# A change to a kernel

A Trainium2 kernel in raw Bass. Each change is traced through the code before it is run; then its result is given, and at the end why.

## The inputs

From the reference program:

~~~python
D_MODEL = 1024
BATCH = 1
SEQ = 512
DEPTH = 2
CHUNK = 64
N_META = 16
Q_BLOCK = 128
HEAD_DIM = 64
DIFF_WIDTH = D_MODEL // 2
FOX_WIDTH = D_MODEL - DIFF_WIDTH
DIFF_HEADS = DIFF_WIDTH // (2 * HEAD_DIM)
FOX_HEADS = FOX_WIDTH // HEAD_DIM
ROT_DIM = HEAD_DIM // 4
ROPE_THETA = 500000.0
RMS_EPS = 1e-6
SUBLN_EPS = 1e-5
COL_SIZES = (DIFF_WIDTH, DIFF_WIDTH, DIFF_WIDTH, DIFF_WIDTH,
             FOX_WIDTH, FOX_WIDTH, FOX_WIDTH, FOX_HEADS, FOX_WIDTH)
D_IN = 4 * DIFF_WIDTH + 4 * FOX_WIDTH + FOX_HEADS
DEPTH_2 = 1
MEM_LEN = 256
NSA_HEADS = 8
NSA_KV_HEADS = 2
NSA_GROUP = NSA_HEADS // NSA_KV_HEADS
SB_HEADS = 8
MIX_WIDTH = (NSA_HEADS + SB_HEADS) * HEAD_DIM
CMP_LEN = 32
CMP_STRIDE = 16
CMP_HIDDEN = 256
SEL_BLOCK = 64
SEL_TOPK = 16
WINDOW = 512
ROT_DIM_2 = HEAD_DIM // 4
MEM_HEADS = 4
D_FF = 2816
NORM_EPS = 1e-6
NEG = -1e30
FORCE_SCORE = 1e4
KV_W = NSA_KV_HEADS * HEAD_DIM
IN_COLS = sum(IN_SPLITS)
_drawn_inputs = setup_inputs
def setup_inputs(seed=0):
    out = dict(first_inputs(seed))
    for name, value in second_inputs(seed + 1).items():
        if name != "x":
            out[name + "_2"] = value
    return out
def setup_inputs(seed=0):
    import zlib
    import numpy as np
    out = dict(_drawn_inputs(seed))
    spreads = {}
    factors = {'forget_bias': 3.593,
     'subln_gain': 5.716,
     'nsa_q_norm_2': 8.0,
     'nsa_kc_norm_2': 8.0,
     'nsa_ks_norm_2': 8.0,
     'nsa_kw_norm_2': 8.0,
     'cmp_pos_k_2': 8.0,
     'cmp_pos_v_2': 3.254,
     'mem_x_norm_2': 8.0,
     'mem_kv_norm_2': 8.0,
     'mem_q_norm_2': 8.0,
     'mem_k_norm_2': 8.0,
     'ffn2_norm_2': 3.24}
    for name, (base, spread) in spreads.items():
        noise = np.random.default_rng([zlib.crc32(name.encode()), seed]).standard_normal(out[name].shape)
        drawn = base * np.exp(spread * noise) if base else spread * noise
        out[name] = __import__('jax').numpy.asarray(drawn.astype(out[name].dtype))
    for name, factor in factors.items():
        out[name] = (out[name] * factor).astype(out[name].dtype)
    return out
~~~

## The kernel

This version passes the check below. Parts that the changes do not touch are left out, as marked.

~~~python
import math
from contextlib import ExitStack
import numpy as np
import concourse.bass as bass
from concourse import mybir
F32 = mybir.dt.float32
F32R = mybir.dt.float32r
I32 = mybir.dt.int32
ALU = mybir.AluOpType
ACT = mybir.ActivationFunctionType
AX = mybir.AxisListType
D = 1024
T = 512
M = 16
L = M + T
KT = 8
# ... lines 17 to 20 left out
def chunk_sizes():
# ... lines 22 to 27 left out
    s += [1024] * 2 + [1024, -1024] * 8 + [1024] * 2 + [1056] * 6 + [1024] * 4
    s += [1024] * 8
    s += [1024] * 6 + [1024] * 2
    s += ffn
# ... lines 32 to 38 stand in the diff
    _n += _w
NCONST = _n
NC0 = CONST["mean"][0]
NC1 = CONST["strictT"][0]
PARAM = {}
_n = 0
for _name, _w in [("g_norm0", 8), ("g_norm1", 8), ("g_final", 8), ("g_ffn1", 8), ("g_mix", 8),
                  ("g_memx", 8), ("g_memkv", 8), ("g_ffn2", 8), ("g_sub0", 1), ("g_sub1", 1),
                  ("g_q", 1), ("g_kc", 1), ("g_ks", 1), ("g_kw", 1), ("g_mq", 1), ("g_mk", 1),
                  ("fb0", 8), ("fb1", 8), ("lam0", 2), ("lam1", 2), ("pe_k", 16), ("pe_v", 16),
                  ("w2k", 256), ("w2v", 128)]:
    PARAM[_name] = (_n, _n + _w)
    _n += _w
NPARAM = _n
class Queue:
    def __init__(self, sem):
        self.sem, self.n, self.items = sem, 0, []
    def last(self):
        return (self.sem, self.n) if self.n else None
    def __call__(self, fn, *waits, alone=True, signal=True):
        w = list(waits)
        if alone:
            w.append(self.last())
        if signal:
            self.n += 1
        self.items.append((w, fn, signal))
        return (self.sem, self.n)
    def emit(self, eng):
        seen = {}
        for waits, fn, signal in self.items:
            need = {}
            flat = list(waits)
            while flat:
                t = flat.pop()
                if t is None:
                    continue
                if isinstance(t, list):
# ... lines 76 to 86 left out
class Ring:
    def __init__(self, count):
        self.rel = [[] for _ in range(count)]
        self.held = [False] * count
        self.age = list(range(count))
        self.now = count
    def take(self, n=1):
        spans = [k for k in range(len(self.rel) - n + 1) if not any(self.held[k:k + n])]
        k = min(spans, key=lambda k: max(self.age[k:k + n]))
        for i in range(k, k + n):
            self.held[i] = True
        return k, [t for r in self.rel[k:k + n] for t in r]
    def free(self, k, n, *toks):
        for i in range(k, k + n):
            self.rel[i], self.held[i], self.age[i] = list(toks), False, self.now
        self.now += 1
def program(nc, wstream, xT, memT, pos, const, param, out):
# ... lines 104 to 107 left out
    for s in sizes:
        offs.append(offs[-1] + 128 * s)
    ctx = ExitStack()
    with ctx:
        def sem(name):
            return ctx.enter_context(nc.semaphore(name))
        def sb(name, shape, dt=F32, at=None):
            return (at or ctx).enter_context(nc.sbuf_tensor(name, shape, dt))
# ... lines 116 to 120 left out
        h = sb("h", [128, KT, L])
        xh = sb("xh", [128, KT, L], F32R)
        xl = sb("xl", [128, KT, L], F32R)
        NRAW, NW = 2, 2
        raw = [sb(f"raw{i}", [128, CW]) for i in range(NRAW)]
        wh = [sb(f"wh{i}", [128, CW], F32R) for i in range(NW)]
# ... lines 127 to 135 stand in the diff
        small = sb("small", [128, 256])
        PS = ctx.enter_context(nc.psum_tensor("ps", [128, 8 * 512], F32))
        banks = Ring(8)
        span = {}
        class psum:
            @staticmethod
            def take(n=2):
                k, w = banks.take(n)
                span[k] = n
                return k, PS[:, 512 * k:512 * (k + n)], w
            @staticmethod
            def free(k, *toks):
                banks.free(k, span[k], *toks)
        def C(name, a=None, b=None):
            lo, hi = CONST[name]
            if lo >= NC1:
                return cst2[0][:, lo - NC1:hi - NC1] if a is None else cst2[0][:, lo - NC1 + a:lo - NC1 + b]
            return cst[:, lo - NC0:hi - NC0] if a is None else cst[:, lo - NC0 + a:lo - NC0 + b]
        def P_(name, a=None, b=None):
            lo, hi = PARAM[name]
            return par[:, lo:hi] if a is None else par[:, lo + a:lo + b]
        def load(name, dst, src, *waits):
            s = sem(name)
# ... lines 159 to 167 stand in the diff
        loaded, parts = {}, {}
        at = {"load": 0, "split": 0, "part": 0, "done": 0, "use": 0}
        rawheld = [False] * NRAW
        def load_chunk():
            c = at["load"]
# ... lines 173 to 175 left out
            at["load"] += 1
# ... lines 177 to 182 left out
        def load_ahead():
            while load_chunk():
                pass
        def split_chunk():
            c = at["split"]
            while c < len(sizes) and whole[c]:
                c += 1
            load_ahead()
            if c not in loaded or at["part"] - at["done"] >= NW:
                return False
            at["split"] = c + 1
            r, w, n = c % NRAW, at["part"] % NW, sizes[c]
            at["part"] += 1
            a = act(lambda e: e.activation(wh[w][:, 0:n], raw[r][:, 0:n], ACT.Copy),
                    loaded[c], wfree[w], alone=False)
            b = pool(lambda e: e.tensor_tensor(wl[w][:, 0:n], raw[r][:, 0:n],
                                               wh[w][:, 0:n].bitcast(F32), ALU.subtract),
# ... lines 200 to 205 left out
        def chunk():
            c = at["use"]
            at["use"] += 1
            while split_chunk():
# ... lines 210 to 225 left out
        def mm(out_, lhsT, rhs, start, stop, *waits, signal=False, onto=False):
            return pe(lambda e: e.matmul(out_, lhsT, rhs, start=start, stop=stop, skip_group_check=onto), *waits,
                      alone=False, signal=signal)
        def mm3(out_, ws, xs, start, stop, *waits, signal=False):
            mm(out_, ws[0], xs[0], start, False, *waits)
            mm(out_, ws[0], xs[1], False, False)
            return mm(out_, ws[1], xs[0], False, stop, signal=signal)
        def tr(out_, in_, *waits, signal=False):
            k = in_.shape[0]
            return pe(lambda e: e.transpose(out_, in_, ident[0:k, 0:k]), *waits,
                      alone=False, signal=signal)
        def copy_act(dst, src, *waits, scale=1.0, func=ACT.Copy, alone=True, **kw):
            return act(lambda e: e.activation(dst, src, func, scale=scale, **kw), *waits, alone=alone)
        def tt(q, dst, a, b, op, *waits, alone=True):
            return q(lambda e: e.tensor_tensor(dst, a, b, op), *waits, alone=alone)
        def stt(dst, a, s, b, op0, op1, *waits, alone=True):
            return dve(lambda e: e.scalar_tensor_tensor(dst, a, s, b, op0, op1), *waits, alone=alone)
        def ts(dst, a, s1, s2, op0, op1=ALU.bypass, *waits, q=None, alone=True):
            return (q or dve)(lambda e: e.tensor_scalar(dst, a, s1, s2, op0, op1), *waits, alone=alone)
        def vcopy(dst, src, *waits, alone=True):
            return dve(lambda e: e.tensor_copy(dst, src), *waits, alone=alone)
        def fill(dst, v, *waits, q=None, alone=True):
            return (q or dve)(lambda e: e.memset(dst, v), *waits, alone=alone)
# ... lines 249 to 252 left out
        def scan(dst, ones, src, *waits):
            return dve(lambda e: e.tensor_tensor_scan(dst, ones, src, 0.0, ALU.mult, ALU.subtract), *waits)
# ... lines 255 to 257 left out
        def phase():
            fence[0] = [pe.last(), dve.last(), act.last(), pool.last()]
            return fence[0]
        for k in range(8):
            span[k] = 1
# ... lines 263 to 269 stand in the diff
        rst_free = [None]
        sums = {}
        def square(k, src, *waits):
# ... lines 273 to 276 left out
            if k:
                t = tt(dve, acc, acc, sq, ALU.add, t, sums[k - 1], alone=False)
                s_free[k % 2] = [t]
            sums[k] = t
        def rstd(n, halves):
            acc = scratch[:, 2, 0:n]
            k, ps, w = psum.take(halves)
            o = ps[:, :].rearrange("p (a b) -> p a b", a=halves)[:, :, 0:n // halves]
            for i in range(halves):
                t = mm(o[:, i, :], C("mean"), acc[:, i * (n // halves):(i + 1) * (n // halves)],
                       True, True, w, sums[KT - 1], t_cst, signal=True)
            s_free[2] = [t]
            r = rst[:, 0:n]
            t = copy_act(r.rearrange("p (a b) -> p a b", a=halves), o, t, rst_free[0], func=ACT.Ln, bias=1e-6,
# ... lines 291 to 296 stand in the diff
            a = copy_act(dst_h, src, *waits, alone=False)
            b = tt(pool, dst_l, src, dst_h.bitcast(F32), ALU.subtract, a, *waits, alone=False)
            return a, b
# ... lines 300 to 313 stand in the diff
            halves = 2 if n > 512 else 1
            k_, ps, w = psum.take(halves)
            m = n // halves
            o = ps[:, :].rearrange("p (a b) -> p a b", a=halves)[:, :, 0:m]
            tok = None
            for i in range(halves):
                for k in range(nk):
                    a, b = c0 + i * m, c0 + (i + 1) * m
# ... lines 322 to 324 left out
        def feature(x_toks, n, c0, evac, xt=None):
            c, hh, ll, tw = chunk()
            def wt(part, k):
                return (hh, ll)[part][:, 128 * k:128 * k + 128]
            k_, o, tok = tile_feature(wt, xt or (xh, xl), x_toks, n, c0, tw)
# ... lines 330 to 332 left out
            if steps is not None:
                next(steps)
                pending.append(steps)
# ... lines 336 to 338 left out
        def token_tiles(x_toks, starts, ncols, evac, xt=None, between=None):
            xt = xt or (xh, xl)
            slots = [psum.take() for _ in range((len(starts) + 1) // 2)]
            toks = []
            for half in range(2):
                c, hh, ll, tw = chunk()
                for i, a in enumerate(starts):
# ... lines 346 to 352 left out
                    toks.append(tok)
                chunk_done(c, tok)
                advance()
                if between is not None:
                    between()
            for i in range(len(starts)):
                k_, ps, w = slots[i // 2]
                t = evac(i, ps[:, 512 * (i % 2):512 * (i % 2) + ncols], toks[len(starts) + i])
                if i % 2:
                    psum.free(k_, prev, t)
# ... lines 363 to 369 stand in the diff
            i = xb_k[0]
            halves = 2 if n > 512 else 1
            k_, ps, w = psum.take(halves)
            m = n // halves
            o = ps[:, :].rearrange("p (a b) -> p a b", a=halves)[:, :, 0:m]
            for j in range(halves):
                t = mm(o[:, j, :], C("rot"), src[:, j * m:(j + 1) * m], True, True, w, t_src, signal=True)
            a = tt(dve, t1b[:, 0, 0:n], src, cos, ALU.mult, t_src, *waits)
            v = t1b[:, 1, 0:n]
            b = tt(dve, v.rearrange("p (a b) -> p a b", a=halves), o,
                   sin.rearrange("p (a b) -> p a b", a=halves), ALU.mult, t)
            psum.free(k_, b)
            for (p0, p1), dst in dsts:
                c = tt(dve, dst, t1b[p0:p1, 0, 0:n], t1b[p0:p1, 1, 0:n], ALU.add)
# ... lines 384 to 394 left out
        osb, fin = tmpn, xb
        fin_free, osb_free = xb_free, tmp_free
        flip = [0]
        bufs = {}
        def attention_buffers(name, scope, start):
            bufs["P"] = sb("Pb" + name, [128, NP, L], at=scope)
            bufs["T"] = [sb(f"PT{name}{i}", [128, 640], at=scope) for i in range(NT)]
            bufs["Tr"] = Ring(NT)
            for k in range(NP):
                Pfree[k] = list(start)
            for k in range(NT):
                bufs["Tr"].free(k, 1, *start)
        def scores(q_lhsT, k_rhs, nkeys, meta, extra, mask, t_in):
            o0 = 112 if meta else 0
            n = nkeys
            k_, ps, w = psum.take(2 if o0 + n > 512 else 1)
            first = min(n, 512 - o0)
            spans = [(0, first)] + ([(first, n)] if n > first else [])
            for a, b in spans:
# ... lines 414 to 416 left out
                if extra is not None:
                    terms += [(extra[0], r, o) for r in extra[1](a, b)]
                if mask is not None and lastpart:
                    mw = mask.shape[1]
                    terms.append((identR[:, :], mask, ps[:, o0 + n - mw:o0 + n]))
                for i, (l_, r_, o_) in enumerate(terms):
                    t = mm(o_, l_, r_, i == 0, i == len(terms) - 1, w, t_in, t_cst, t_ident,
                           signal=(lastpart and i == len(terms) - 1))
            return k_, ps[:, o0:o0 + n], t
        def row_max(k_, S, t):
            c = nmk[0]
            nmk[0] = (c + 1) % 8
            return c, reduce(nm[:, c:c + 1], S, ALU.max, t, nm_free[c], alone=False, negate=True)
        def row_exp(k_, S, c, t_max, rs_ap, *waits):
            p = Pk[0]
            Pk[0] = (p + 1) % NP
            a = copy_act(bufs["P"][:, p, 0:S.shape[1]], S, t_max, Pfree[p], *waits, func=ACT.Exp,
# ... lines 434 to 437 left out
        def flip_pe(p, t, cols, src=None):
            k_, ps, w = psum.take((len(cols) + 3) // 4)
            src = bufs["P"][:, p, :] if src is None else src
            for j, (a, b) in enumerate(cols):
                t2 = tr(ps[0:b - a, 128 * j:128 * j + 128], src[:, a:b], w, t, t_ident, signal=(j == len(cols) - 1))
            if p is not None:
                Pfree[p] = [t2]
            return k_, ps, t2, 128 * len(cols)
        def flip_copy(k_, ps, t2, n, q):
            i, w2 = bufs["Tr"].take()
            buf = bufs["T"][i]
            if q is dve:
                t3 = vcopy(buf[:, 0:n], ps[:, 0:n], t2, w2, alone=False)
            else:
                t3 = copy_act(buf[:, 0:n], ps[:, 0:n], t2, w2, alone=False)
            psum.free(k_, t3)
            return i, buf, t3
# ... lines 455 to 461 stand in the diff
                nonlocal nxt
                while nxt < len(units) and nxt <= s + units[nxt]["ahead"]:
                    S[nxt] = units[nxt]["score"]()
                    nxt += 1
            more(-1)
            if 0 in S:
                mx[0] = row_max(*S[0])
            while s < len(units) or flips or pvs or later:
                got = None
                if s < len(units):
                    if s not in S:
                        more(s)
                        mx[s] = row_max(*S[s])
                    k_, S_, _ = S.pop(s)
                    c, t = mx.pop(s)
                    got = row_exp(k_, S_, c, t, units[s]["sum"], *units[s]["sum_waits"]())
                fl = [(f, flip_pe(f["p"], f["t"], f["blocks"])) for due, f in flips if due <= s]
                flips = [(due, f) for due, f in flips if due > s]
                more(s)
                for job, (i, buf, t3) in pvs:
                    tok = job["pv"](buf, t3)
                    flip_free(i, tok)
                    if job["end"] is not None:
                        later.append(job["end"](tok))
                if s + 1 in S:
                    mx[s + 1] = row_max(*S[s + 1])
                if s < len(units) and "start" in units[s]:
                    later.append(units[s]["start"]())
                if got is not None:
# ... lines 491 to 497 stand in the diff
            f = flip[0]
            flip[0] ^= 1
            w_ = 128 * ntile
            d = osb[0:nq, f, 0:w_]
            if scale_bc is not None:
                t = tt(dve, d.rearrange("p (a b) -> p a b", a=heads), o_ap.rearrange("p (a b) -> p a b", a=heads),
                       scale_bc, ALU.mult, t_o, osb_free[f])
# ... lines 505 to 510 left out
            k_, ps, w = psum.take(1)
            for j in range(ntile):
                t2 = tr(ps[:, 128 * j:128 * j + nq], d[:, 128 * j:128 * j + 128], w, t, signal=(j == ntile - 1))
            if d is not o_ap:
# ... lines 515 to 519 left out
            if gate is None:
                t3 = vcopy(g, src, t2, fin_free[f])
            elif gain is None:
                t3 = tt(dve, g, src, gate, ALU.mult, t2, fin_free[f], *waits)
            else:
                for j in range(ntile):
                    t3 = stt(g[:, j, :], src[:, j, :], gain, gate[:, j, :], ALU.mult, ALU.mult, t2, fin_free[f], *waits,
                             alone=(j == 0))
            psum.free(k_, t3)
            a, b = split(xh[:, dst_t0:dst_t0 + ntile, col0:col0 + nq], xl[:, dst_t0:dst_t0 + ntile, col0:col0 + nq],
                         g, t3, *waits)
            fin_free[f] = [a, b]
            toks += [a, b]
        rs_free = [None, None]
        oa_free = [None]
        def drain(gen):
# ... lines 536 to 561 stand in the diff
        QB = sb("QB", [128, 8, L], at=one)
        KA = sb("KA", [128, 4, L], at=one)
        KB = sb("KB", [128, 4, L], at=one)
        VA = sb("VA", [128, 5, T], at=one)
# ... lines 566 to 572 stand in the diff
            a = 64 * (1 - k % 2)
# ... lines 574 to 580 stand in the diff
        starts = [0] + [M + 128 * i for i in range(4)]
        def evac_copy(dst, src, k_, tok, *waits, scale=1.0, q=None):
            t = copy_act(dst, src, tok, *waits, scale=scale, alone=False) if q is None else \
                vcopy(dst, src, tok, *waits, alone=False)
            psum.free(k_, t)
            return t
        for l in range(2):
            full = l == 0
            n_q, c_q = (L, 0) if full else (T, M)
# ... lines 590 to 593 left out
            x_toks = norm(f"g_norm{l}", h, 0, L, 2, xh, xl, ph)
            halves_q = 2 if full else 1
            def roped(dsts, cos_cols, n, scale):
                def evac(k_, o, tok):
                    i = xb_k[0]
                    xb_k[0] ^= 1
                    x_ = xb[:, i, 0:n]
                    hv = 2 if n > 512 else 1
                    t = copy_act(three(x_, n, hv), o, tok, xb_free[i], scale=scale, alone=False)
                    psum.free(k_, t)
                    yield True
                    a, b, c = rope(x_, t, n, C("cos", *cos_cols), C("sin", *cos_cols), dsts, ph, t_cst)
                    xb_free[i] = [a, b]
# ... lines 607 to 616 left out
            def fq_evac(c):
                def evac(k_, o, tok):
                    for j, ((p0, p1), dst) in enumerate(q_dsts(QB, c, cols)):
                        t = copy_act(three(dst, n_q, halves_q), o[p0:p1, :, :], tok, ph, t_b1, scale=0.125, alone=False)
                    psum.free(k_, t)
                return evac
            def fk_evac(c):
                def evac(k_, o, tok):
                    evac_copy(three(KB[:, c, :], L, 2), o, k_, tok, ph, q=dve)
# ... lines 626 to 628 left out
                feature(x_toks, n_q, c_q, fq_evac(c))
            for c in range(4):
                feature(x_toks, L, 0, roped([((0, 128), KA[:, c, :])], (0, L), L, 1.0))
                feature(x_toks, L, 0, fk_evac(c))
# ... lines 633 to 638 stand in the diff
                t2 = tt(dve, LF[0:rows, 0, 8 * i:8 * i + 8], ps[0:rows, 256:264], P_(f"fb{l}")[0:rows], ALU.add,
                        tok, ph, t_par)
                return [t, t2]
            token_tiles(x_toks, starts, 264, last_v)
            z_, a_, b_ = LF[:, 0, :], LF[:, 1, :], LF[:, 2, :]
            t = stt(a_, z_, -1.0, z_, ALU.mult, ALU.max)
            t = copy_act(a_, a_, t, func=ACT.Exp, scale=-1.0)
            t = copy_act(a_, a_, t, func=ACT.Ln, bias=1.0)
            t = stt(b_, z_, 0.0, a_, ALU.min, ALU.subtract, t)
            k_, ps, w = psum.take()
            tr(ps[0:8, 112:128], LF[0:16, 2, 0:8], w, t, t_ident)
            for i in range(4):
                t = tr(ps[0:8, 128 * (i + 1):128 * (i + 2)], LF[:, 2, 8 * i + 8:8 * i + 16], signal=(i == 3))
            fill(onesr, 1.0, Pfree[0])
            ncm = bufs["P"][0:8, 1, :]
# ... lines 654 to 660 stand in the diff
                    t = copy_act(three(G[:, c, cols[0]:cols[1]], n_q, halves_q), o, tok, ph,
                                 func=ACT.Silu, alone=False)
                    psum.free(k_, t)
                return evac
# ... lines 665 to 667 left out
            att = phase()
# ... lines 669 to 671 left out
            def head_end(l, kind, i, ok, O, nq, c0, par_, t_pv, att):
                def used(t):
                    psum.free(ok, t)
                gate = G[:, 0:4, c0:c0 + nq] if kind == "diff" else G[:, 4:8, c0:c0 + nq]
                if kind == "diff":
                    f = flip[0]
                    sq = osb[0:nq, f, 0:512]
                    ms = small[0:nq, 48:52]
                    t = copy_act(sq, O, t_pv, osb_free[f], func=ACT.Square, alone=False)
                    yield True
                    t = reduce(ms, sq.rearrange("p (a b) -> p a b", a=4), ALU.add, t, alone=False)
                    t = copy_act(ms, ms, t, func=ACT.Ln, scale=1.0 / 128, bias=1e-5, alone=False)
                    t = copy_act(ms, ms, t, func=ACT.Exp, scale=-0.5, alone=False)
                    yield True
                    g = finish_tile(O, t, nq, 4, ms.unsqueeze(2).to_broadcast([nq, 4, 128]), False, 4, 0, c0, gate,
                                    gsub[l], ao_toks, used, att)
                elif i < 0:
                    g = finish_tile(O, t_pv, nq, 8, None, True, 4, 4, c0, gate, None, ao_toks, used, att)
                else:
                    recip(rr[:, par_, 0:8], rs[:, par_, 0:8], t_pv, alone=False)
                    rs_free[par_] = dve.last()
                    g = finish_tile(O, t_pv, nq, 8, rr[:, par_, 0:8].unsqueeze(2).to_broadcast([128, 8, 64]), False,
                                    4, 4, c0, gate, None, ao_toks, used, att)
# ... lines 695 to 697 left out
            def unit(l, kind, i, m, index, Q, K, V, c0, att, t_nc):
                par_ = (i + 1) % 2
                n = M + 128 * (i + 1)
                blocks = [(0, M)] + [(M + 128 * j, M + 128 * j + 128) for j in range(i + 1)]
                nh, hd = (4, 128) if kind == "diff" else (8, 64)
# ... lines 703 to 709 stand in the diff
                    def pv(buf, t3):
                        if hh == 0:
                            outs[(kind, i)] = psum.take(1)
                        ok, ops, ow = outs[(kind, i)]
                        for j, (a, b) in enumerate(blocks):
                            tv = mm(ops[:, hd * hh:hd * hh + hd], buf[0:b - a, 128 * j:128 * j + 128],
# ... lines 716 to 719 left out
                def end(tok):
                    ok, ops, ow = outs[(kind, i)]
                    return head_end(l, kind, i, ok, ops[:, 0:512], 128, c0, par_, tok, att)
                def job(p, t):
                    if kind == "fox":
                        return dict(p=p, t=t, blocks=blocks, pv=pv_of(m), end=end if m == 7 else None)
                    pair.append((p, t))
                    if m % 2 == 0:
                        return None
                    (p0, ta), (p1, tb) = pair
                    del pair[:]
                    q0, q1 = rr[:, par_, m - 1:m], rr[:, par_, m:m + 1]
# ... lines 732 to 738 stand in the diff
                    return dict(p=p0, t=t, blocks=blocks, pv=pv_of(m // 2), end=end if m == 7 else None, lag=2)
                return dict(ahead=1 if i == 3 else 2, score=score, sum=rs[:, par_, m:m + 1],
                            sum_waits=lambda: [rs_free[par_]], job=job)
            for kind in ("diff", "fox"):
                Q, K, V = (QA, KA, VA) if kind == "diff" else (QB, KB, VB)
                nh, hd, t0 = (4, 128, 0) if kind == "diff" else (8, 64, 4)
                tiles = ([-1] if full else []) + [0, 1, 2, 3]
                for i in tiles:
                    par_ = (i + 1) % 2
                    nq = 16 if i < 0 else 128
                    c0 = 0 if i < 0 else M + 128 * i
                    if i < 0:
                        ok, ops, ow = psum.take(1)
                        O = ops[0:16, 0:512]
                        sk, sps, sw = psum.take(1)
                        for m in range(8):
                            o = sps[0:16, 16 * m:16 * m + 16]
                            if kind == "diff":
# ... lines 757 to 765 stand in the diff
                        Pk[0] = (p + 1) % NP
                        Pv = bufs["P"][0:16, p, 0:128]
                        P3 = Pv.rearrange("p (a b) -> p a b", a=8)
                        mx = small[0:16, 32:40]
                        t = reduce(mx, S3, ALU.max, t)
                        t = tt(dve, P3, S3, mx.unsqueeze(2).to_broadcast([16, 8, 16]), ALU.subtract, t, Pfree[p])
                        psum.free(sk, t)
                        t = copy_act(Pv, Pv, t, func=ACT.Exp)
                        t = reduce(mx, P3, ALU.add, t)
                        t = recip(mx, mx)
                        t = tt(dve, P3, P3, mx.unsqueeze(2).to_broadcast([16, 8, 16]), ALU.mult)
# ... lines 777 to 783 stand in the diff
                            t2 = tr(tps[0:16, 16 * hh:16 * hh + 16], bufs["P"][0:16, p, a:a + 16], tw, t,
                                    signal=hh == nh - 1)
                        Pfree[p] = [t2]
                        pi, w2 = bufs["Tr"].take()
                        buf = bufs["T"][pi]
                        t3 = vcopy(buf[0:16, 0:16 * nh], tps[0:16, 0:16 * nh], t2, w2)
                        psum.free(tk, t3)
                        for hh in range(nh):
                            t_pv = mm(ops[0:16, hd * hh:hd * hh + hd], buf[0:16, 16 * hh:16 * hh + 16],
                                      V[0:16, 0, hd * hh:hd * hh + hd], True, True, ow, t3, signal=True)
                        flip_free(pi, t_pv)
                        drain(head_end(l, kind, i, ok, O, 16, c0, None, t_pv, att))
                        continue
                    units += [unit(l, kind, i, m, n_units + m, Q, K, V, c0, att, t_nc) for m in range(8)]
                    n_units += 8
            attention(units)
            ao = list(ao_toks)
            def res_evac(c, scale=None):
                def evac(k_, o, tok):
                    hv = o.shape[1]
                    dst = three(h[:, c, cols[0]:cols[1]], n_q, hv)
                    t = tt(dve, dst, dst, o, ALU.add, tok, alone=False)
# ... lines 806 to 810 left out
        one.close()
        ph = phase()
        r, t_r = rstd(T, 1)
        for k in range(KT):
            t = stt(h[:, k, M:L], h[:, k, M:L], P_("g_final", k, k + 1), r, ALU.mult, ALU.mult, t_r, alone=False)
            square(k, h[:, k, M:L], t)
        rst_free[0] = t
        def ffn(gain, ph, again=False, extra=None):
# ... lines 819 to 823 left out
            for f in range(FT):
                k_, ps, w = psum.take()
                for s in range(2):
                    c, hh, ll, tw = chunk()
                    for k in range(KT):
                        a = 128 * k
                        t = mm3(ps[:, 512 * s:512 * s + 512], (hh[:, a:a + 128], ll[:, a:a + 128]),
                                (xh[:, k, M:L], xl[:, k, M:L]), k == 0, k == KT - 1, w, tw, x_toks[k],
# ... lines 832 to 836 left out
                a = copy_act(xb[:, i, 0:T], ps[:, 0:512], tg, xb_free[i], func=ACT.Silu, alone=False)
                b = tt(dve, tmpn[:, i, 0:T], xb[:, i, 0:T], ps[:, 512:1024], ALU.mult, a, t, tmp_free[i], alone=False)
                psum.free(k_, b)
                xb_free[i] = b
                p, q = split(aH[:, f, :], aL[:, f, :], tmpn[:, i, 0:T], b, ph)
                tmp_free[i] = [p, q]
                act_toks.append([p, q])
# ... lines 844 to 863 left out
        ph = phase()
# ... lines 865 to 904 left out
        QN = sb("QN", [128, 8, T], at=nsa)
# ... lines 906 to 908 left out
        KC = sb("KC", [128, 32], at=nsa)
# ... lines 910 to 916 left out
        ph = phase()
        t_c2 = load("d_cst2", cst2[0][:, :], const[:, NC1:NCONST], ph)
# ... lines 919 to 927 left out
        def head_norm(src, sq_src, t_src, n, gain, dst, *waits):
# ... lines 929 to 935 left out
            t = stt(dst, src, gain, s, ALU.mult, ALU.mult, t, *waits)
# ... lines 937 to 1020 left out
        def gate_exp(br, i, ps, tok):
            return copy_act(Gt[:, i, 8 * br:8 * br + 8], ps[:, 256:264], tok, ph, func=ACT.Exp, scale=-1.0, alone=False)
# ... lines 1023 to 1029 left out
        def compressed_keys():
            ce = small[:, 64:192].rearrange("p (c h n) -> p c h n", c=2, h=2)
            fill(small[:, 64:192], 0.0)
# ... lines 1033 to 1037 left out
            k_, ps, w = psum.take(1)
            for mt in range(2):
                t = mm(ps[:, 0:64], P_("w2k", 128 * mt, 128 * mt + 128), hid[:, 0, mt, :], mt == 0, mt == 1, w, t_hid,
# ... lines 1041 to 1044 left out
            k_, ps, w = psum.take(1)
            for g in range(2):
                for mt in range(2):
                    t2 = mm(ps[0:32, 64 * g:64 * g + 64], hid[:, 1, mt, 32 * g:32 * g + 32],
                            P_("w2v", 64 * mt, 64 * mt + 64), mt == 0, mt == 1, w, t_hid, signal=True)
# ... lines 1050 to 1056 left out
            k_, ps, w = psum.take(1)
            t3 = mm(ps[:, 0:64], C("blk"), sq, True, True, w, t3, signal=True)
            t3 = copy_act(sq, ps[:, 0:64], t3, func=ACT.Ln, bias=1e-6, alone=False)
            psum.free(k_, t3)
            t3 = copy_act(sq, sq, t3, func=ACT.Exp, scale=-0.5)
            t = stt(x_, x_, P_("g_kc"), sq, ALU.mult, ALU.mult, t3)
            yield
            a, b, c = rope(x_, t, 64, small[:, 64:128], small[:, 128:192],
                           [((0, 64), kcx[0:64, 64:128]), ((64, 128), kcx[64:128, 64:128])], t_ce)
            vcopy(KC[0:64, :], kcx[0:64, 64:96], c)
            vcopy(KC[64:128, :], kcx[64:128, 96:128], c, alone=False)
# ... lines 1068 to 1071 left out
        ts(Gt[:, :, :], Gt[:, :, :], 1.0, None, ALU.add, ALU.bypass, act.last())
# ... lines 1073 to 1075 left out
        cmp_.close()
        att = phase()
        attention_buffers("2", nsa, att)
        ao = []
# ... lines 1080 to 1089 stand in the diff
            P3 = Pv.rearrange("p (a b) -> p a b", a=8)
            mx = small[:, 32:40]
            reduce(mx, S3, ALU.max, t)
            t = tt(dve, P3, S3, mx.unsqueeze(2).to_broadcast([128, 8, 32]), ALU.subtract, cfree[0])
            psum.free(sk, t)
            t = copy_act(Pv, Pv, t, func=ACT.Exp)
            yield True
            tt(dve, P3, P3, C("cmp01", 32 * i, 32 * i + 32).unsqueeze(1).to_broadcast([128, 8, 32]), ALU.mult, t)
            reduce(mx, P3, ALU.add)
            ts(mx, mx, 1e-30, None, ALU.max)
            recip(mx, mx)
            tt(dve, mx, mx, Gt[:, i, 0:8], ALU.mult)
            t = tt(dve, P3, P3, mx.unsqueeze(2).to_broadcast([128, 8, 32]), ALU.mult)
# ... lines 1103 to 1105 left out
            buf = scratch[:, 1, 0:256]
            t3 = copy_act(buf, r[1][:, 0:256], r[2], cfree[1], alone=False)
            psum.free(r[0], t3)
            yield True
            ok, ops, ow = psum.take(1)
            for m in range(8):
                tv = mm(ops[:, 64 * m:64 * m + 64], buf[:, 128 * (m // 4):128 * (m // 4) + 128], VC[:, m, :],
# ... lines 1113 to 1121 left out
        def nsa_unit(i, br, m):
            c0 = 128 * i
            n = 128 * (i + 1)
            blocks = [(128 * j, 128 * j + 128) for j in range(i + 1)]
            def score():
                return scores(QN[:, m, c0:c0 + 128], lambda a, b: KSW[:, br, a:b], n, False, None, causalR, [att])
            def pv(buf, t3):
                if m == 0:
                    nsa_out[(i, br)] = psum.take(1)
                ok, ops, ow = nsa_out[(i, br)]
                a = 128 * br + 64 * (m % 2)
                for j in range(i + 1):
                    tv = mm(ops[:, 64 * m:64 * m + 64], buf[:, 128 * j:128 * j + 128], VSW[:, j, a:a + 64],
                            j == 0, j == i, ow, t3, signal=(j == i))
                return tv
            def end(tok):
# ... lines 1138 to 1140 left out
                rs_free[br] = ts(rs[:, br, 0:8], rs[:, br, 0:8], 1e-30, None, ALU.max, ALU.bypass, tok)
                rs_free[br] = recip(r, rs[:, br, 0:8])
                tt(dve, r, r, Gt[:, i, 8 * (br + 1):8 * (br + 1) + 8], ALU.mult)
                u = scratch[:, 2, 0:512]
                t = tt(dve, u.rearrange("p (a b) -> p a b", a=8), ops[:, 0:512].rearrange("p (a b) -> p a b", a=8),
                       r.unsqueeze(2).to_broadcast([128, 8, 64]), ALU.mult, tok)
                psum.free(ok, t)
                t = tt(dve, oa, oa, u, ALU.add, oa_tok[0])
# ... lines 1149 to 1159 left out
        att = phase()
# ... lines 1161 to 1260 left out
        ph = phase()
# ... lines 1262 to 1278 left out
        att = phase()
        ao = []
        mem_out = {}
        def mem_unit(i, m):
            c0 = 128 * i
            def score():
                return scores(QM[:, m, c0:c0 + 128], lambda a, b: KM[:, m // 2, a:b], 256, False, None, None, [att])
            def pv(buf, t3):
# ... lines 1287 to 1289 left out
                for j in range(2):
                    tv = mm(ops[:, 64 * m:64 * m + 64], buf[:, 128 * j:128 * j + 128], VM[:, j, 64 * m:64 * m + 64],
                            j == 0, j == 1, ow, t3, signal=(j == 1))
                return tv
            def end(tok):
# ... lines 1295 to 1297 left out
                yield from finish_tile(ops[:, 0:256], tok, 128, 4, r.unsqueeze(2).to_broadcast([128, 4, 64]), False, 2, 0,
                                       M + c0, None, None, ao, lambda t: psum.free(ok, t), att)
# ... lines 1300 to 1303 left out
        for half in range(2):
            c, hh, ll, tw = chunk()
            for mm_i in range(4):
                m = 4 * half + mm_i
                def wt(part, k, m=mm_i, hh=hh, ll=ll):
                    return (hh, ll)[part][:, 512 * k + 128 * m:512 * k + 128 * m + 128]
                k_, o, tok = tile_feature(wt, (xh, xl), [ao] * 2, T, M, tw, nk=2)
                t = tt(dve, h[:, m, M:L], h[:, m, M:L], o[:, 0, :], ALU.add, tok, alone=False)
                psum.free(k_, t)
                square(m, h[:, m, M:L], t)
# ... lines 1314 to 1317 left out
        sync(lambda e: e.dma_start(out, h[:, :, M:L]).then_inc(s_out, 16), dve.last(), alone=False, signal=False)
# ... lines 1319 to 1336 left out
def constants():
    c = np.zeros((128, NCONST), np.float32)
    def put(name, v):
        c[:, CONST[name][0]:CONST[name][1]] = v
    i = np.arange(128)
    put("ident", np.eye(128))
    put("mean", 1.0 / D)
    put("blk", (i[:, None] // 64 == i[None, :] // 64) / 64.0)
    rot = np.zeros((128, 128))
    for b in (0, 64):
        for d in range(8):
            rot[b + d + 8, b + d] = -1.0
            rot[b + d, b + d + 8] = 1.0
    put("rot", rot)
# ... lines 1351 to 1356 stand in the diff
    q = i[:, None, None] + 128 * np.arange(4)[None, :, None]
    seen = (16 * n[None, None, :] + 31 <= q) & (n[None, None, :] < 31)
    put("cmpadd", np.where(seen, 0.0, NEG).reshape(128, 128))
    put("cmp01", np.where(seen, 1.0, 0.0).reshape(128, 128))
    d = i % 64
    theta = np.float32(500000.0)
    f8 = theta ** (-np.arange(0, 16, 2, dtype=np.float32) / np.float32(16))
    put("freq", np.where(d < 16, f8[d % 8], 0.0)[:, None])
    inv = (np.float32(1.0) / (theta ** (np.arange(0, 16, 2, dtype=np.float32) / np.float32(16)))).astype(np.float32)
    ang = np.where(d < 16, inv[d % 8], 0.0).astype(np.float32)[:, None] * np.arange(L, dtype=np.float32)[None, :]
    put("cos", np.cos(ang.astype(np.float64)))
    put("sin", np.sin(ang.astype(np.float64)))
# ... lines 1369 to 1377 left out
def pieces_of(w, sizes):
    at, out = 0, []
    for n in sizes:
        out.append(w[:, at:at + n])
        at += n
    return out
def weights(a):
    out = []
    for l in range(2):
# ... lines 1387 to 1391 left out
        out += by_halves(fv[:, 0:256]) + by_halves(np.concatenate([fv[:, 256:512], ff], axis=1))
        out += by_cols(dg) + by_cols(fg)
        out += by_cols(a["w_out"][l])
    def ffn(wg, wu, wd):
# ... lines 1396 to 1399 left out
        for m in range(8):
            for f0, f1 in ((0, 8), (8, 16), (16, 22)):
                r.append(d[:, f0:f1, 128 * m:128 * m + 128].reshape(-1))
# ... lines 1403 to 1449 left out
    return np.concatenate([parts[n] for n in PARAM], axis=1)
def kernel(**inputs):
# ... lines 1452 to 1465 left out
    args = [nc.dram_tensor(k, v.shape, mybir.dt.from_np(v.dtype), kind="ExternalInput").ap() for k, v in arrays.items()]
    args.append(nc.dram_tensor("out", (128, KT, T), F32, kind="ExternalOutput").ap())
# ... lines 1468 to 1471 left out
~~~

## The check

Each version is built for the chip and then run in the instruction-level simulator with its race detector on. The run must end, and the outputs must be finite and agree with the reference within bounds. A version can fail by a data race, a semaphore race, a deadlock, NaN or inf, wrong values, a read of memory that it has not written, or a refusal by the build. The simulator fills memory that was never written with NaN and refuses most reads of bytes that still belong to an earlier tile.

## Change 1, to the kernel above

~~~diff
--- before.py
+++ after.py
@@ -32,7 +32,7 @@
     return s
 CONST = {}
 _n = 0
-for _name, _w in [("ident", 128), ("causal", 128), ("chunk", 64),
+for _name, _w in [("ident", 128), ("causal", 128), ("chunk", 64), ("pick", 8),
                   ("mean", 128), ("blk", 128), ("rot", 128), ("freq", 1), ("cos", L), ("sin", L),
                   ("strictT", 128), ("tri", 128), ("negone", 128), ("cmpadd", 128), ("cmp01", 128)]:
     CONST[_name] = (_n, _n + _w)
@@ -127,9 +127,9 @@
         wl = [sb(f"wl{i}", [128, CW], F32R) for i in range(NW)]
         cst = sb("cst", [128, NC1 - NC0])
         identR = sb("identR", [128, 128], F32R)
-        maskR = sb("maskR", [128, 192], F32R)
+        maskR = sb("maskR", [128, 200], F32R)
         ident = identR[:, :].bitcast(F32)
-        causalR, chunkR = maskR[:, 0:128], maskR[:, 128:192]
+        causalR, chunkR, pickR = maskR[:, 0:128], maskR[:, 128:192], maskR[:, 192:200]
         xb = sb("xb", [128, 2, L])
         cst2 = [None]
         par = sb("par", [128, NPARAM])
@@ -159,9 +159,9 @@
             sync(lambda e: e.dma_start(dst, src).then_inc(s, 16), *waits, alone=False, signal=False)
             return (s, 16)
         t_x = [load(f"d_x{i}", h[:, 2 * i:2 * i + 2, :], xT[:, 2 * i:2 * i + 2, :]) for i in range(4)]
-        t_par = load("d_par", par[:, :], param)
         t_mats = load("d_mats", xb[:, 0, 0:NC0], const[:, 0:NC0])
         t_cst = load("d_cst", cst[:, :], const[:, NC0:NC1])
+        t_par = load("d_par", par[:, :], param)
         rawsem = [sem(f"d_raw{i}") for i in range(NRAW)]
         rawfree = [[] for _ in range(NRAW)]
         wfree = [[] for _ in range(NW)]
@@ -263,7 +263,7 @@
             psum.free(k, fill(PS[:, 512 * k:512 * k + 512], 0.0, alone=False))
         table(LN_EXP)
         copy_act(identR[:, :], xb[:, 0, 0:128], t_mats)
-        t_ident = copy_act(maskR[:, :], xb[:, 0, 128:320])
+        t_ident = copy_act(maskR[:, :], xb[:, 0, 128:328])
         scratch = sb("scratch", [128, 4, L])
         s_free = [[] for _ in range(4)]
         rst = sb("rst", [128, L])
@@ -291,6 +291,7 @@
                          alone=False)
             psum.free(k, t)
             return r, copy_act(r, r, t, func=ACT.Exp, scale=-0.5, alone=False)
+        xb_free = [t_ident, None]
         tmpn = sb("tmpn", [128, 2, L])
         tmp_free = [None, None]
         def split(dst_h, dst_l, src, *waits):
@@ -300,14 +301,27 @@
         def norm(gain, src, c0, n, halves, dst_h, dst_l, *waits):
             r, t_r = rstd(n, halves)
             toks = []
-            t = None
+            late = []
+            def low(q, k, dst, u, high, a, free, i):
+                b = tt(q, dst, u, high, ALU.subtract, a, *waits, alone=False)
+                free[i] = toks[k] = [a, b]
             for k in range(KT):
-                u = tmpn[:, k % 2, 0:n]
+                buf, free = ((tmpn, tmp_free), (xb, xb_free))[k % 4 // 2]
+                u, i = buf[:, k % 2, 0:n], k % 2
                 t = stt(u, src[:, k, c0:c0 + n], P_(gain, k, k + 1), r, ALU.mult, ALU.mult,
-                        t_r, tmp_free[k % 2], t_par, *waits, alone=False)
-                a, b = split(dst_h[:, k, c0:c0 + n], dst_l[:, k, c0:c0 + n], u, t, *waits)
-                tmp_free[k % 2] = [a, b]
-                toks.append([a, b])
+                        t_r, free[i], t_par, *waits, alone=False)
+                while late:
+                    low(*late.pop())
+                dh, dl = dst_h[:, k, c0:c0 + n], dst_l[:, k, c0:c0 + n]
+                a = copy_act(dh, u, t, *waits, alone=False)
+                toks.append(None)
+                args = (k, dl, u, dh.bitcast(F32), a, free, i)
+                if k % 3 == 1:
+                    late.append((dve,) + args)
+                else:
+                    low(pool, *args)
+            while late:
+                low(*late.pop())
             rst_free[0] = t
             return toks
         def tile_feature(wt, xt, x_toks, n, c0, tw, nk=KT, cols=None):
@@ -363,7 +377,6 @@
                 elif i == len(starts) - 1:
                     psum.free(k_, t)
                 prev = t
-        xb_free = [t_ident, None]
         xb_k = [0]
         t1b = scratch
         def rope(src, t_src, n, cos, sin, dsts, *waits):
@@ -455,7 +468,7 @@
         def flip_free(i, tok):
             bufs["Tr"].free(i, 1, tok)
         def attention(units):
-            nxt, S, mx = 0, {}, {}
+            nxt, S, mx, turn = 0, {}, {}, 0
             flips, pvs, later = [], [], []
             s = 0
             def more(s):
@@ -491,7 +504,10 @@
                     job = units[s]["job"](*got)
                     if job is not None:
                         flips.append((s + job.get("lag", 1), job))
-                pvs = [(f, flip_copy(*r, dve if s % 2 else act)) for f, r in fl]
+                pvs = []
+                for f, r in fl:
+                    turn = 1 - turn
+                    pvs.append((f, flip_copy(*r, dve if turn else act)))
                 later = [g for g in later if next(g, False)]
                 s += 1
         def finish_tile(o_ap, t_o, nq, heads, scale_bc, copy, ntile, dst_t0, col0, gate, gain, toks, used, *waits):
@@ -536,26 +552,26 @@
             for _ in gen:
                 pass
         lam_init = [0.8 - 0.6 * math.exp(-0.3 * l) for l in range(2)]
-        neglam = [None, None]
-        t_lam = None
+        neglam = [small[:, 8 * l + 5:8 * l + 6] for l in range(2)]
+        gsub = [small[:, 8 * l + 6:8 * l + 7] for l in range(2)]
         fill(small[:, 0:64], 0.0)
-        t_small = dve.last()
-        for l in range(2):
-            b = 8 * l
-            tt(dve, small[0:64, b:b + 1], P_(f"lam{l}", 0, 1)[0:64], P_(f"lam{l}", 1, 2)[0:64], ALU.mult, t_par)
-            t = tt(dve, small[64:128, b + 1:b + 2], P_(f"lam{l}", 0, 1)[64:128], P_(f"lam{l}", 1, 2)[64:128], ALU.mult)
-            k_, ps, w = psum.take()
-            t = mm(ps[:, 0:2], C("mean"), small[:, b:b + 2], True, True, w, t, t_cst, signal=True)
-            t = copy_act(small[:, b + 2:b + 4], ps[:, 0:2], t, scale=1024.0, func=ACT.Exp)
-            psum.free(k_, t)
-            t = tt(dve, small[:, b + 4:b + 5], small[:, b + 3:b + 4], small[:, b + 2:b + 3], ALU.subtract, t)
-            t_lam = ts(small[:, b + 5:b + 6], small[:, b + 4:b + 5], -lam_init[l], None, ALU.add)
-            ts(small[:, b + 6:b + 7], P_(f"g_sub{l}"), 1.0 - lam_init[l], None, ALU.mult)
-            neglam[l] = small[:, b + 5:b + 6]
-        gsub = [small[:, 6:7], small[:, 14:15]]
+        t_lam = [None]
+        def lambdas():
+            for l in range(2):
+                b = 8 * l
+                tt(dve, small[0:64, b:b + 1], P_(f"lam{l}", 0, 1)[0:64], P_(f"lam{l}", 1, 2)[0:64], ALU.mult, t_par)
+                t = tt(dve, small[64:128, b + 1:b + 2], P_(f"lam{l}", 0, 1)[64:128], P_(f"lam{l}", 1, 2)[64:128],
+                       ALU.mult)
+                k_, ps, w = psum.take(1)
+                t = mm(ps[:, 0:2], C("mean"), small[:, b:b + 2], True, True, w, t, t_cst, signal=True)
+                t = copy_act(small[:, b + 2:b + 4], ps[:, 0:2], t, scale=1024.0, func=ACT.Exp)
+                psum.free(k_, t)
+                t = tt(dve, small[:, b + 4:b + 5], small[:, b + 3:b + 4], small[:, b + 2:b + 3], ALU.subtract, t)
+                ts(neglam[l], small[:, b + 4:b + 5], -lam_init[l], None, ALU.add)
+                ts(gsub[l], P_(f"g_sub{l}"), 1.0 - lam_init[l], None, ALU.mult)
+            ts(gq8, P_("g_q"), 0.125, None, ALU.mult)
+            t_lam[0] = ts(gmq8, P_("g_mq"), 0.125, None, ALU.mult)
         gq8, gmq8 = small[:, 16:17], small[:, 17:18]
-        ts(gq8, P_("g_q"), 0.125, None, ALU.mult)
-        t_prep = ts(gmq8, P_("g_mq"), 0.125, None, ALU.mult)
         one = ExitStack()
         attention_buffers("1", one, [])
         QA = sb("QA", [128, 8, L], at=one)
@@ -566,7 +582,6 @@
         VB = sb("VB", [128, 5, T], at=one)
         G = sb("G", [128, 8, L], at=one)
         NCh = sb("NCh", [128, L], F32R, at=one)
-        NCl = sb("NCl", [128, L], F32R, at=one)
         LF = sb("LF", [128, 3, 40], at=one)
         onesr = bufs["P"][0:8, 0, :]
         for k in range(8):
@@ -574,7 +589,6 @@
             fill(QA[a:a + 64, k, :], 0.0, q=pool, alone=False)
             fill(QB[a:a + 64, k, :], 0.0, q=pool, alone=False)
         fill(NCh[:, :].bitcast(F32), 0.0, q=pool)
-        fill(NCl[:, :].bitcast(F32), 0.0, q=pool)
         t_b1 = fill(LF[:, :, :], 0.0, q=pool)
         def q_dsts(Q, tile, cols):
             return [((0, 64), Q[0:64, 2 * tile, cols[0]:cols[1]]), ((64, 128), Q[64:128, 2 * tile + 1, cols[0]:cols[1]])]
@@ -633,6 +647,8 @@
             for c in range(2):
                 token_tiles(x_toks, starts, 256, v_evac(VA, c))
             token_tiles(x_toks, starts, 256, v_evac(VB, 0))
+            if full:
+                lambdas()
             def last_v(i, ps, tok):
                 rows = 16 if i == 0 else 128
                 t = vcopy(VB[0:rows, i, 256:512], ps[0:rows, 0:256], tok, ph, alone=False)
@@ -654,7 +670,8 @@
             t = scan(ncm, onesr, ps[0:8, 112:640], t, Pfree[1])
             psum.free(k_, t)
             Pfree[0] = [t]
-            t_nc = list(split(NCh[0:8, :], NCl[0:8, :], ncm, t, ph, t_b1))
+            t = copy_act(NCh[0:8, :], ncm, t, ph, t_b1)
+            t_nc = tt(dve, NCh[32:40, :], ncm, NCh[0:8, :].bitcast(F32), ALU.subtract, t)
             Pfree[1] = t_nc
             def gate_evac(c):
                 def evac(k_, o, tok):
@@ -703,7 +720,7 @@
                 def score():
                     ex = None
                     if kind == "fox":
-                        ex = (identR[:, m:m + 1].to_broadcast([128, 128]), lambda a, b: (NCh[:, a:b], NCl[:, a:b]))
+                        ex = (pickR[:, m:m + 1].to_broadcast([128, 128]), lambda a, b: (NCh[:, a:b],))
                     return scores(Q[:, m, c0:c0 + 128], lambda a, b: K[:, m // 2, a:b], n, True, ex,
                                   causalR if kind == "fox" else chunkR, [att, t_nc])
                 def pv_of(hh):
@@ -732,7 +749,7 @@
                     P = bufs["P"]
                     t = recip(rr[:, par_, m - 1:m + 1], rs[:, par_, m - 1:m + 1], ta, tb)
                     rs_free[par_] = t
-                    t = tt(dve, q1, q1, neglam[l], ALU.mult, t_lam)
+                    t = tt(dve, q1, q1, neglam[l], ALU.mult, t_lam[0])
                     t = ts(P[:, p1, 0:n], P[:, p1, 0:n], q1, None, ALU.mult)
                     t = stt(P[:, p0, 0:n], P[:, p0, 0:n], q0, P[:, p1, 0:n], ALU.mult, ALU.add)
                     Pfree[p1] = [t]
@@ -757,9 +774,8 @@
                                 t = mm(o, Q[:, m, 0:16], K[:, m // 2, 0:16], True, True, sw, att, signal=m == 7)
                             else:
                                 mm(o, Q[:, m, 0:16], K[:, m // 2, 0:16], True, False, sw, att)
-                                for part in (NCh, NCl):
-                                    mm(o, ident[:, m:m + 1].to_broadcast([128, 16]), part[:, 0:16].bitcast(F32),
-                                       False, False, t_nc)
+                                mm(o, pickR[:, m:m + 1].bitcast(F32).to_broadcast([128, 16]),
+                                   NCh[:, 0:16].bitcast(F32), False, False, t_nc)
                                 t = mm(o, ident[:, 0:16], causalR[:, 0:16].bitcast(F32), False, True, signal=m == 7)
                         S3 = sps[0:16, 0:128].rearrange("p (a b) -> p a b", a=8)
                         p = Pk[0]
@@ -777,7 +793,7 @@
                         if kind == "diff":
                             P4 = Pv.rearrange("p (a m b) -> p a m b", a=4, m=2)
                             t = stt(P4[:, :, 0, :], P4[:, :, 1, :], neglam[l][0:16], P4[:, :, 0, :], ALU.mult, ALU.add,
-                                    t_lam)
+                                    t_lam[0])
                         tk, tps, tw = psum.take(1)
                         for hh in range(nh):
                             a = 16 * (2 * hh if kind == "diff" else hh)
@@ -1080,10 +1096,10 @@
         def compressed(i):
             oa, c0 = OA[:, i % 2, :], 128 * i
             sk, sps, sw = psum.take(1)
+            mm(sps[:, 0:256], ident, C("cmpadd", 32 * i, 32 * i + 32).unsqueeze(1).to_broadcast([128, 8, 32]),
+               True, False, sw, att, t_c2)
             for m in range(8):
-                o = sps[:, 32 * m:32 * m + 32]
-                mm(o, QN[:, m, c0:c0 + 128], KC[:, :], True, False, sw, att, t_c2)
-                t = mm(o, ident, C("cmpadd", 32 * i, 32 * i + 32), False, True, signal=(m == 7))
+                t = mm(sps[:, 32 * m:32 * m + 32], QN[:, m, c0:c0 + 128], KC[:, :], False, m == 7, signal=(m == 7))
             yield True
             S3 = sps[:, 0:256].rearrange("p (a b) -> p a b", a=8)
             Pv = scratch[:, 0, 0:256]
@@ -1351,6 +1367,7 @@
     put("causal", np.where(i[None, :] > i[:, None], NEG, 0.0))
     put("strictT", np.where(i[:, None] >= i[None, :], NEG, 0.0))
     put("chunk", np.where((i[None, 64:] >= 64) & (i[:, None] < 64), NEG, 0.0))
+    put("pick", (i[:, None] == np.arange(8)) | (i[:, None] == 32 + np.arange(8)))
     put("tri", np.where(i[:, None] >= i[None, :], -1.0, 0.0))
     put("negone", -1.0)
     n = np.arange(32)
~~~

### Trace

**Step 1. The hunks.**
- `CONST`: `("pick", 8)` goes before `mean`, so NC0 becomes 128+128+64+8 = 328. NC1 and NCONST shift by 8.
- `maskR` grows to 200 columns, with `pickR` as 192:200.
- `t_par` is loaded after `t_mats` and `t_cst` instead of before them. The `maskR` copy reads `xb[:, 0, 128:328]`.
- `xb_free` is defined earlier. `norm` rotates over four buffers, two in `tmpn` and two in `xb`, and puts the low part of k = 1, 4, 7 on the Vector queue, one iteration late.
- `attention`: `turn` alternates the flip copies between Vector and Scalar.
- The lambda block becomes `lambdas()`, called in layer 0. `t_lam` becomes a list. `t_small` and `t_prep` go.
- `NCl` goes. Its rows live in `NCh[32:40]`, and `pickR` selects both rows.
- `compressed`: one masked start matmul over 256 columns, then eight accumulating matmuls.
- `constants`: `put("pick", ...)`.

**Step 2. Constants and loads.** `const[:, 0:NC0]` goes to `xb[:, 0, 0:NC0]`, 328 columns of 528, so it fits. Offsets are ident 0, causal 128, chunk 256, pick 320. The copy of 128:328 fills `maskR` 0:200, so 192:200 is pick. `cst` is NC1−NC0 wide, a difference that does not change, and `C` subtracts NC0 or NC1. Space: +32 bytes for `maskR`, −2112 for `NCl`, a net fall. `t_par` keeps its own semaphore, so its place in the load order changes no wait.

**Step 3. `norm`, by hand.** `(tmpn, xb)[k % 4 // 2]` gives: k=0 tmpn0, 1 tmpn1, 2 xb0, 3 xb1, 4 tmpn0, 5 tmpn1, 6 xb0, 7 xb1.
- k=0: `stt` into tmpn0, Scalar copy, then `low(pool)`.
- k=1: `toks.append(None)`; the low part is put in `late`.
- k=2: `stt` into xb0 waits `xb_free[0] = t_ident`, the second Scalar copy out of xb0. That copy has the default `alone=True`, so the `identR` copy is complete too. Then `late.pop()` runs k=1 on Vector, waiting on its `a`, and sets `tmp_free[1]` and `toks[1]`.
- k=4: late; tmpn0 waits k=0's pair. k=5: `stt` waits `tmp_free[1]`, set at k=2. Then low 4 runs.
- k=6: xb0 waits k=2's pair. k=7: xb1 waits k=3's pair; its low part runs in the trailing `while late`.

Does any slot get reused before its low part has been recorded? The longest delay is one iteration and reuse comes after four, so no. Could Vector block for ever on `a`? `a` of k=1 needs only `stt` 1, which was issued earlier, so there is no cycle. The argument tuple `(q, k, dl, u, high, a, free, i)` matches `low`'s order.

**Step 4. Vector reading its own `stt` output.** Low 1 reads tmpn1, written by `stt` 1 on the same engine. The Trainium skill's Vector page says queue order does not make such a read safe. Here low waits on `a`, and `a` waits on `t` of that `stt`, so the order runs through a semaphore. Both inputs start at partition 0, which avoids the different-quadrant hazard.

**Step 5. Who else uses xb?** `roped` waits `xb_free[i]` and the feed-forward code waits `xb_free[i]`. `fin_free, osb_free = xb_free, tmp_free` binds the same list objects, and `norm` assigns elements rather than the name. Every printed user therefore sees `norm`'s tokens. The users in left-out lines (865 to 1260) cannot be checked.

**Step 6. `turn`.** It is assigned in `attention` itself and not inside `more`, so no nonlocal is needed. Each copy takes its own slot and waits `t2, w2`; the choice of engine changes neither wait. This closes.

**Step 7. `lambdas()`.** The call comes after `token_tiles(... VB, 0)`, whose slots are freed in its evacuation loop, and `psum.take(1)` needs one bank. Printed features free their bank before yielding. The first `tt` waits `t_par`, and `alone` orders it after the memset of `small[:, 0:64]`. The matmul reads all 128 partitions of two columns: each column has one half computed and the other half zeroed by that fill. Copies and `ts` are each ordered by `alone`. `gq8` is bound before the call.

Readers: `t_lam[0]` is evaluated inside `job` and in the i<0 branch, both traced after the call. In layer 0, `gsub[l]` is read in `finish_tile` with `att` in the waits, and `att = phase()` includes `dve.last()` taken after `lambdas`. Layer 1's values are written in the same call. `t_small` and `t_prep` are in no printed reader; the left-out lines cannot be checked.

**Step 8. `NCh` rows.** `copy_act(NCh[0:8, :], ncm, t, ph, t_b1)`, then `tt(dve, NCh[32:40, :], ncm, NCh[0:8, :]...)`. Inputs start at partition 0 and the output at 32. Is an output in another quadrant legal? The Vector page's held-instruction model tracks input and output start quadrants separately and its hang rule concerns two inputs only, so these operands fall outside that hazard. The `tt` no longer names `ph` or `t_b1`. It waits `t`, the Scalar copy that waited on both, so the zero fill by Pool and layer 0's matmul reads are ordered before the write. The matmul waits only the Vector token `t_nc`, which follows the Scalar write through `t`.

Rows 8:32 and 40:128 keep the fill's zeros, so no unwritten row enters the sum. `Pfree[1] = t_nc` is now a tuple; `emit` flattens lists and takes tuples, so printed waits accept it. `(NCh[:, a:b],)` is a one-element tuple, as the comprehension needs.

Value: column m of pick is 1 at rows m and 32+m, so the sum is high[m] + low[m], what the two former matmuls gave. In the 16-row branch, `pickR[:, m:m+1].bitcast(F32)` gives the same.

**Step 9. `compressed`.** The first matmul starts over columns 0:256 of one bank, with ident times `cmpadd` broadcast to [128, 8, 32], 256 elements per partition. Element 32m+n is `cmpadd[n]`, as before. Is accumulation into sub-columns right? By the PSUM page, the start clears the bank's bits and sets them on its columns; matmuls without start then add. m=0 adds to 0:32, m=3 to 96:128, m=7 to 224:256 and carries stop; last_mm has no hardware effect. No second start occurs in the bank, so no bits are lost.

`NEG` + s equals s + `NEG`, so masked rows behave as before. `att` and `t_c2` sit on the first matmul; later ones follow it in Tensor order, and the signal on m=7 covers the earlier ones, since matmuls complete in program order. Two matters remain: a 2-D output beside a 3-D moving operand of equal count, and the group check that `onto=False` leaves on. The group is open when the eight arrive and the last one closes it; the Trainium skill does not say how that check counts.

**Step 10. Weighing.** No printed line gives a race, a missing write or a wrong sum. What stays open is builder acceptance of step 9's shapes, the group check there, and unseen users of `xb` or the removed names. The riskiest new access is `norm`'s reuse of `xb`, closed by `t_r, free[i], t_par` with `xb_free = [t_ident, None]`. The forecast is a pass, with refusal by the build as the main alternative.

Verdict before the run: it passes the check (chance of passing: 80 in 100).

### Result

The version passed the check.

## Why change 1 passed

A near version read memory that it had not written, or went out of bounds:

~~~text
RuntimeError: Attempt to read data for sbuf tensor xl (id: 8) accessed memory that's uninitialized
~~~

From that version to this one:

~~~diff
--- before.py
+++ after.py
@@ -302,5 +302,8 @@
             r, t_r = rstd(n, halves)
             toks = []
-            t = later = None
+            late = []
+            def low(q, k, dst, u, high, a, free, i):
+                b = tt(q, dst, u, high, ALU.subtract, a, *waits, alone=False)
+                free[i] = toks[k] = [a, b]
             for k in range(KT):
                 buf, free = ((tmpn, tmp_free), (xb, xb_free))[k % 4 // 2]
@@ -308,18 +311,16 @@
                 t = stt(u, src[:, k, c0:c0 + n], P_(gain, k, k + 1), r, ALU.mult, ALU.mult,
                         t_r, free[i], t_par, *waits, alone=False)
+                while late:
+                    low(*late.pop())
                 dh, dl = dst_h[:, k, c0:c0 + n], dst_l[:, k, c0:c0 + n]
-                if later is not None:
-                    toks[later[0]].append(tt(dve, *later[1:], alone=False))
-                    free_at = later_free
-                    free_at[0][free_at[1]] = toks[later[0]]
-                    later = None
                 a = copy_act(dh, u, t, *waits, alone=False)
+                toks.append(None)
+                args = (k, dl, u, dh.bitcast(F32), a, free, i)
                 if k % 3 == 1:
-                    later, later_free = (k, dl, u, dh.bitcast(F32), ALU.subtract, a, *waits), (free, i)
-                    toks.append([a])
+                    late.append((dve,) + args)
                 else:
-                    b = tt(pool, dl, u, dh.bitcast(F32), ALU.subtract, a, *waits, alone=False)
-                    free[i] = [a, b]
-                    toks.append([a, b])
+                    low(pool, *args)
+            while late:
+                low(*late.pop())
             rst_free[0] = t
             return toks
~~~

The delayed low parts in `norm` are where the near version broke. `KT` is 8 and `k % 3 == 1` holds for k = 1, 4 and 7. Each is put in `late` and issued after the next iteration's `stt`: k=1 at k=2, k=4 at k=5. For k=7 there is no next iteration, so only the trailing `while late: low(*late.pop())` issues it. That call writes `xl[:, 7, ...]`, completes `toks[7]`, and sets `xb_free[1]`.

The near version emitted `later` only in the following iteration, after that iteration's `stt`. After k=7 the loop ended, the tuple was dropped, and `toks[7]` stayed `[a]`, covering the high part alone. The message says data read from `xl` is uninitialized. It names no slice, but the lines that differ leave k=7 as the only tile of `xl` that `norm` does not write, so the read that failed is of `xl` at k=7; the reading instruction is not named.

The deciding rule comes from the code and the message: every deferred write must be issued before its consumer reads. In this version `low` also replaces the `None` in `toks[k]` for all eight k before `return toks`, so no consumer gets an empty wait. Slots are reused after four iterations, while the longest delay is one, so `free[i]` is current at each reuse. A pass settles nothing about the chip.

The trace in hindsight. The forecast was right. Step 3 decided it: it ran k = 0 to 7 and closed k=7 with "its low part runs in the trailing `while late`", exactly the work the near version dropped. Recounted and correct: `NC0` 328, the slot rotation, 2112 bytes for `NCl`, 32 for `maskR`.

The result settles step 9's doubts: the builder accepted the 2-D output beside the broadcast operand, and the run in the simulator raised nothing on the accumulation with `onto=False`. Steps 5 and 7 rested partly on left-out lines, for users of `xb`, `t_small` and `t_prep`; this build and run met no fault there. Step 10 named the reuse of `xb` as the riskiest access; the near run shows that the final flush was the nearer danger.

To carry over. When a loop defers a write to its next iteration, list which trips defer and check that the last one is flushed after the loop, with its token recorded before the consumer takes the list.
